# A change to a kernel

A Trainium2 kernel in Tile for eight cores. Each change is traced through the code before it is run; then its result is given, and at the end why.

## The inputs

From the reference program:

~~~python
D_MODEL = 1024
BATCH = 1
SEQ = 2048
DEPTH = 2
CHUNK = 64
N_EVEN = (DEPTH + 1) // 2
N_ODD = DEPTH // 2
A_WIDTH = D_MODEL // 2
A_HEAD_DIM = 128
A_HEADS = A_WIDTH // A_HEAD_DIM
A_SUB = 8
A_NSUB = CHUNK // A_SUB
B_WIDTH = D_MODEL // 2
B_HEAD_DIM = 64
B_HEADS = B_WIDTH // B_HEAD_DIM
B_DECAY_LORA = 64
B_ICL_LORA = 64
B_VRES_LORA = 32
C_WIDTH = D_MODEL
C_BLOCKS = 4
C_BLOCK_DIM = C_WIDTH // C_BLOCKS
C_CONV = 4
C_POW = 8.0
EVEN_SPLITS = (A_WIDTH, 2 * A_WIDTH, 3 * A_WIDTH, 4 * A_WIDTH, 4 * A_WIDTH + B_WIDTH, 4 * A_WIDTH + 2 * B_WIDTH, 4 * A_WIDTH + 3 * B_WIDTH, 4 * A_WIDTH + 4 * B_WIDTH)
EVEN_COLS = 4 * A_WIDTH + 5 * B_WIDTH
ODD_COLS = 2 * C_WIDTH
DEEPNORM_ALPHA = (2.0 * DEPTH) ** 0.25
DEEPNORM_BETA = (8.0 * DEPTH) ** -0.25
LN_EPS = 1e-5
RMS_EPS = 1e-6
B_GN_EPS = B_HEAD_DIM * 1e-5
kernel_name = 'hybrid_hgrn2_rwkv7_rglru_deepnorm_encoder'
_first_inputs = setup_float32
_narrow_inputs = setup_float32
~~~

The reference program's inputs, by name, type and shape, before any split over the cores:

~~~text
x: bfloat16 [1, 2048, 1024]
c: bfloat16 [1, 1024]
ada_w: bfloat16 [2, 1024, 3072]
ada_b: bfloat16 [2, 3072]
ln_g: bfloat16 [2, 1024]
ln_b: bfloat16 [2, 1024]
ev_w_in: bfloat16 [1, 1024, 4608]
ev_w_out: bfloat16 [1, 1024, 1024]
a_lb_logits: bfloat16 [1, 512]
a_norm_g: bfloat16 [1, 512]
b_mu: bfloat16 [1, 5, 512]
b_w0: bfloat16 [1, 512]
b_w1: bfloat16 [1, 512, 64]
b_w2: bfloat16 [1, 64, 512]
b_a0: bfloat16 [1, 512]
b_a1: bfloat16 [1, 512, 64]
b_a2: bfloat16 [1, 64, 512]
b_kk: bfloat16 [1, 512]
b_ka: bfloat16 [1, 512]
b_rk: bfloat16 [1, 8, 64]
b_gn_g: bfloat16 [1, 512]
b_gn_b: bfloat16 [1, 512]
b_vmu: bfloat16 [0, 512]
b_v0: bfloat16 [0, 512]
b_v1: bfloat16 [0, 512, 32]
b_v2: bfloat16 [0, 32, 512]
od_w_in: bfloat16 [1, 1024, 2048]
od_conv_w: bfloat16 [1, 4, 1024]
od_conv_b: bfloat16 [1, 1024]
od_wa: bfloat16 [1, 4, 256, 256]
od_ba: bfloat16 [1, 4, 256]
od_wx: bfloat16 [1, 4, 256, 256]
od_bx: bfloat16 [1, 4, 256]
od_lam: bfloat16 [1, 1024]
od_w_out: bfloat16 [1, 1024, 1024]
~~~

## The kernel

This version passes the check below. Parts that the changes do not touch are left out, as marked.

~~~python
import ml_dtypes
import numpy as np
import concourse.bass as bass
from concourse import mybir
ACT = mybir.ActivationFunctionType
ALU = mybir.AluOpType
AX = mybir.AxisListType
BF = mybir.dt.bfloat16
F32 = mybir.dt.float32
U16 = mybir.dt.uint16
GROUPS = [list(range(8))]
SQRT2 = 2.0 ** 0.5
EXPM05 = float(np.exp(-0.5))
LEVELS_A = (1, 2, 4, 8, 16)
LEVELS_B = (1, 2, 4, 8, 16, 32, 64)
def input_shard_spec():
    ax = ("core_a", "core_b", "hbm")
    r = {"ada_w": (None, None, ax), "ada_b": (None, ax), "b_rk": (None, ax, None), "b_w2": (None, None, ax), "b_a2": (None, None, ax)}
    for nm in ("b_w0", "b_a0", "b_kk", "b_ka", "b_gn_g", "b_gn_b"):
        r[nm] = (None, ax)
    return r
def _constants():
    p = np.arange(128)[:, None]
    f = np.arange(128)[None, :]
    eye = (p == f).astype(np.float32)
    strict = (p < f).astype(np.float32)
    incl = (p <= f).astype(np.float32)
    bd = ((p // 64) == (f // 64)).astype(np.float32)
    bd2 = ((p // 64) == np.arange(2)[None, :]).astype(np.float32)
    eye64 = ((p % 64) == np.arange(64)[None, :]).astype(np.float32)
    c16 = np.concatenate([eye, strict, incl, strict, incl, bd, bd2, eye64], 1)
    ma = []
    s, t = p % 32, np.arange(32)[None, :]
    ma.append(s == t)
    for m in LEVELS_A:
        ma.append(((s // m) % 2 == 0) & (t // m == s // m + 1))
    mb, mbt = [], []
    for m in LEVELS_B:
        up = ((p // m) % 2 == 0) & (f // m == p // m + 1)
        mb.append(up)
        pass
    cu = np.concatenate(ma + mb, 1).astype(np.uint16)
    cf = np.concatenate([eye, np.tile((np.arange(8) % 2)[None, :], (128, 1))], 1).astype(np.float32)
    return c16.astype(ml_dtypes.bfloat16), cu, cf
def kernel(tc, ins, outs):
    nc = tc.nc
    V, S, G, T = nc.vector, nc.scalar, nc.gpsimd, nc.tensor
    pid = nc.partition_id()
    head = pid // 2
    par = pid % 2
    c16n, cun, cfn = _constants()
    def tt(out, a, b, op=ALU.mult, e=None):
        (e or V).tensor_tensor(out=out, in0=a, in1=b, op=op)
    def ts(out, a, s1, s2=None, op0=ALU.mult, op1=ALU.add, e=None):
        if s2 is None:
            (e or V).tensor_scalar(out=out, in0=a, scalar1=s1, scalar2=None, op0=op0)
        else:
            (e or V).tensor_scalar(out=out, in0=a, scalar1=s1, scalar2=s2, op0=op0, op1=op1)
    def stt(out, a, s, b, op0=ALU.mult, op1=ALU.add):
        V.scalar_tensor_tensor(out=out, in0=a, scalar=s, in1=b, op0=op0, op1=op1)
    def act(out, a, f, bias=None, scale=None):
        kw = {}
        if bias is not None:
            kw["bias"] = bias
        if scale is not None:
            kw["scale"] = scale
        S.activation(out=out, in_=a, func=f, **kw)
    from contextlib import ExitStack
    with ExitStack() as es:
        sp = es.enter_context(tc.sbuf_pool(name="sp", bufs=1))
        CLS = [(2064, 13), (4224, 10), (8192, 4), (16384, 4)]
        CLSA = [(2048, 8), (4608, 2)]
        SHARED = ("GT", "hp", "wl", "gAt0", "gAt1", "yc", "yn", "CAH", "cxa", "tr", "sin")
        class Pool:
            def __init__(self, cls, pre):
                self.cls, self.pre = cls, pre
            def tile(self, shape, dt, name=None, tag=None):
                n = 4 if dt == F32 else 2
                for d in shape[1:]:
                    n *= d
                if name in SHARED:
                    flat = sp.tile([128, 512], BF, name=name, tag="c1024", bufs=6)
                    v = flat[0:shape[0], 0:n // 2]
                    v = v.bitcast(dt) if dt != BF else v
                    nm = "abcdef"[:len(shape) - 1]
                    return v.rearrange("p (" + " ".join(nm) + ") -> p " + " ".join(nm), **{a: d for a, d in zip(nm, shape[1:])}) if len(shape) > 2 else v
                if n <= 1024:
                    return sp.tile(list(shape), dt, name=name, **({"tag": tag} if tag else {}))
                for sz, bufs in self.cls:
                    if n <= sz:
                        flat = sp.tile([128, sz // 2], BF, name=name, tag=f"{self.pre}{sz}", bufs=bufs)
                        v = flat[0:shape[0], 0:n // 2]
                        if dt != BF:
                            v = v.bitcast(dt)
                        if len(shape) > 2:
                            nm = "abcdef"[:len(shape) - 1]
                            v = v.rearrange("p (" + " ".join(nm) + ") -> p " + " ".join(nm), **{a: d for a, d in zip(nm, shape[1:])})
                        return v
                raise ValueError((name, n))
        cp = sb = Pool(CLS, "c")
        ap_ = Pool(CLSA, "a")
        pz = es.enter_context(tc.psum_pool(name="pz", bufs=6))
        pa = es.enter_context(tc.psum_pool(name="pa", bufs=2))
        def sml(dt=F32, shape=(128, 512)):
            return pz.tile(list(shape), dt, name="sml", tag="sml")
        def smlA(dt=F32, shape=(128, 512)):
            return pa.tile(list(shape), dt, name="smlA", tag="smlA")
        def big(shape=(128, 512), f=None):
            return [(f or sml)(shape=shape) for _ in range(2)]
        def sa_(shape, dt=BF, name="t"):
            return ap_.tile(list(shape), dt, name=name)
        def st(shape, dt=BF, name="t"):
            return sb.tile(list(shape), dt, name=name)
        ld_ = nc.sync.dma_start
        la_ = nc.scalar.dma_start
        cT = cp.tile([128, 8], BF, name="cT")
        SM1 = cp.tile([14, 128], BF, name="SM1")
        cI = cp.tile([128, 128], BF, name="cI")
        ada = cp.tile([128, 2, 8, 384], BF, name="ada")
        xo = cp.tile([128, 2, 1024], BF, name="xo")
        VR = cp.tile([8, 2, 64], BF, name="VR")
        xs = ins["x"][0].rearrange("(c r p) d -> p c r d", p=128, c=2)
        adw = [ins["ada_w"][l].rearrange("(k p) n -> p k n", p=128) for l in range(2)]
        ld_(out=cT[:], in_=ins["c"][0].rearrange("(k p) -> p k", p=128))
        for h in range(2):
            la_(out=ada[:, 0, 4 * h:4 * h + 4], in_=adw[0][:, 4 * h:4 * h + 4])
        ld_(out=cI[:], in_=nc.inline_tensor(np.ascontiguousarray(c16n[:, 0:128]), name="cid")[:])
        ld_(out=SM1[0:6, :], in_=ins["ada_b"].rearrange("l (g p) -> (l g) p", p=128))
        ld_(out=SM1[6:14, :], in_=ins["b_mu"][0][3:5].rearrange("q (m p) -> (q m) p", p=128))
        ld_(out=VR[0:3], in_=ins["b_mu"][0][0:3, bass.ds(pid * 64, 64)].unsqueeze(1).broadcast_to([3, 2, 64]))
        for i, nm in enumerate(("b_w0", "b_a0", "b_kk", "b_ka")):
            ld_(out=VR[3 + i:4 + i], in_=ins[nm][:, :].unsqueeze(1).broadcast_to([1, 2, 64]))
        ld_(out=VR[7:8], in_=ins["b_rk"][0].unsqueeze(1).broadcast_to([1, 2, 64]))
        for c in range(2):
            la_(out=xo[:, c, :], in_=xs[:, c, bass.ds(pid, 1), :].rearrange("p r d -> p (r d)"))
        wB = cp.tile([128, 8, 4, 64], BF, name="wB")
        wl = cp.tile([128, 4, 2, 64], BF, name="wl")
        wz = cp.tile([128, 8, 512], BF, name="wz")
        lo2 = cp.tile([128, 64], BF, name="lo2")
        c16 = cp.tile([128, c16n.shape[1] - 128], BF, name="c16")
        cf = cp.tile([128, cfn.shape[1]], F32, name="cf")
        cu = cp.tile([128, cun.shape[1]], U16, name="cu")
        ev = ins["ev_w_in"][0].rearrange("(k p) n -> p k n", p=128)
        evB = [ev[:, :, o:o + 512] for o in (2048, 2560, 3072, 4096)]
        evA = ev[:, :, 0:2048].rearrange("p k (q n) -> p k q n", q=4)
        def loads_after_mod0(mo):
            V.tensor_copy(out=wB[0:1, 0, 0, 0:1], in_=mo[0:1, 0:1])
            with tc.manual_schedule(engines={mybir.EngineType.SP}):
                for q in range(3):
                    ld_(out=wB[:, :, q, :], in_=evB[q][:, :, bass.ds(pid * 64, 64)])
        ident = cI[:]
        mask4 = c16[:, 0:512].rearrange("p (a b) -> p a b", a=4)
        bdones = c16[:, 512:640]
        bd2 = c16[:, 640:642]
        eye64 = c16[:, 642:706]
        mA = [cu[:, 32 * i:32 * i + 32] for i in range(6)]
        mB = [cu[:, 192 + 128 * i:192 + 128 * i + 128] for i in range(7)]
        identf = cf[:, 0:128]
        epsc = cp.tile([128, 3], F32, name="epsc")
        G.memset(epsc[:, 0:1], 64e-5)
        G.memset(epsc[:, 1:2], 1e-6)
        G.memset(epsc[:, 2:3], 0.5e-5)
        psm = sml(BF, (128, 16))
        T.transpose(psm[:, 0:14], SM1[:], ident[0:14, 0:14])
        sm1 = cp.tile([128, 14], BF, name="sm1")
        V.tensor_copy(out=sm1[:], in_=psm[:, 0:14])
        adab = sm1[:, 0:6].rearrange("p (l g) -> p l g", l=2)
        muz = sm1[:, 6:14].rearrange("p (q m) -> p q m", q=2)
        cth = cp.tile([128, 8], F32, name="cth")
        cond = cp.tile([128, 8], BF, name="cond")
        act(cth[:], cT[:], ACT.Tanh, scale=0.5)
        stt(cth[:], cth[:], 1.0, cT[:], op0=ALU.add, op1=ALU.mult)
        ts(cond[:], cth[:], 0.5)
        mods = [None, None]
        def modulation(l):
            pm = sml(shape=(128, 4))
            for i in range(3):
                for k in range(8):
                    T.matmul(pm[:, i:i + 1], lhsT=ada[:, l, k, 128 * i:128 * i + 128], rhs=cond[:, k:k + 1], start=(k == 0), stop=(k == 7))
            mo = cp.tile([128, 4], F32, name=f"mo{l}")
            V.memset(mo[:, 3:4], 0.0)
            tt(mo[:, 0:3], pm[:, 0:3], adab[:, l, :], ALU.add)
            if l == 0:
                loads_after_mod0(mo)
            me = cp.tile([128, 8, 4], F32, name=f"me{l}")
            with tc.collective(replica_groups=GROUPS, shared_outs=[me[:]], sems=1) as cc:
                inc = cc.remote_dma_broadcast_einops(me[:], mo[:], remote_sem=cc.sems[0], repeat="R p f -> S p R f")
                cc.wait_inc(cc.sems[0], inc, acquire=[me[:]])
            md = cp.tile([128, 24], F32, name=f"md{l}")
            V.tensor_copy(out=md[:].rearrange("p (r i) -> p r i", i=3), in_=me[:, :, 0:3])
            ts(md[:, 8:24], md[:, 8:24], 1.0, op0=ALU.add)
            mods[l] = md
            return md
        md = modulation(0)
        hTo = cp.tile([128, 8, 2, 128], BF, name="hTo")
        pxs = []
        for h in range(2):
            px = sml(BF, (128, 4, 2, 128))
            for kk in range(4):
                for c in range(2):
                    T.transpose(px[:, kk, c, :], xo[:, c, 128 * (4 * h + kk):128 * (4 * h + kk) + 128], ident)
            for kk in range(4):
                k = 4 * h + kk
                if kk % 2:
                    act(hTo[:, k], px[:, kk], ACT.Identity, scale=md[:, 8 + k:9 + k], bias=md[:, k:k + 1])
                else:
                    ts(hTo[:, k], px[:, kk], md[:, 8 + k:9 + k], md[:, k:k + 1])
        HH = [cp.tile([128, 2, 8, 2, 2, 128], BF, name=f"H{q}") for q in range(2)]
        H = [HH[q // 2][:, q % 2] for q in range(4)]
        with tc.collective(replica_groups=GROUPS, shared_outs=[h[:] for h in H], sems=4) as cc:
            for q in range(4):
                inc = cc.remote_dma_broadcast_einops(
                    H[q][:].rearrange("p r k c t -> p r (k c t)"), hTo[:, 2 * q:2 * q + 2].rearrange("p k c t -> p (k c t)"),
                    remote_sem=cc.sems[q], repeat="R p f -> S p R f")
                cc.wait_inc(cc.sems[q], inc, acquire=[H[q][:]])
        wA = cp.tile([128, 8, 4, 128], BF, name="wA")
        gnb = cp.tile([128, 2, 64], BF, name="gnb")
        ang = cp.tile([128, 128], BF, name="ang")
        SM2 = cp.tile([80, 128], BF, name="SM2")
        wo = [cp.tile([128, 8, 1024], BF, name="wo0"), None]
        lnr = cp.tile([128, 2, 2, 1024], BF, name="lnr")
        V.tensor_copy(out=wB[0:1, 0, 3, 0:1], in_=hTo[0:1, 7, 0, 0:1])
        with tc.manual_schedule(engines={mybir.EngineType.SP}):
            ld_(out=wB[:, :, 3, :], in_=evB[3][:, :, bass.ds(pid * 64, 64)])
            ld_(out=wl[:, :, 0, :], in_=ins["b_w1"][0].rearrange("(m p) n -> p m n", p=128))
            ld_(out=wl[:, :, 1, :], in_=ins["b_a1"][0].rearrange("(m p) n -> p m n", p=128))
# ... lines 227 to 242 left out
        U = []
        def bproj(grp):
            P = [big() for _ in grp]
            PH = None
# ... lines 247 to 252 left out
            if grp[0] == 0:
                PH = smlA(shape=(128, 4))
# ... lines 255 to 257 left out
            for i, q in enumerate(grp):
                if q < 3:
# ... lines 260 to 264 left out
                    U.append(u)
                else:
                    gth = st([128, 1024], F32, name="gth")
                    for n in range(2):
# ... lines 269 to 272 left out
        wl1 = cp.tile([128, 2, 4, 2, 64], BF, name="wl1")
# ... lines 274 to 276 left out
        PEQ = {mybir.EngineType.PE}
        with tc.manual_schedule(engines=PEQ):
# ... lines 279 to 281 left out
            vf = cp.tile([128, 8], F32, name="vf")
# ... lines 283 to 298 left out
        hall = st([128, 8, 2, 2, 128], name="hall")
        with tc.collective(replica_groups=GROUPS, shared_outs=[hall[:]], sems=1) as cc:
            inc = cc.remote_dma_broadcast_einops(hall[:].rearrange("p r j c t -> p r (j c t)"), hp[:].rearrange("p j c t -> p (j c t)"),
                                                 remote_sem=cc.sems[0], repeat="R p f -> S p R f")
            cc.wait_inc(cc.sems[0], inc, acquire=[hall[:]])
        V.tensor_copy(out=wo[0][0:1, 0, 0:1], in_=hp[0:1, 0, 0, 0:1])
        with tc.manual_schedule(engines={mybir.EngineType.SP}):
            ld_(out=wo[0][:], in_=ins["ev_w_out"][0].rearrange("(k p) n -> p k n", p=128))
            for l in range(2):
                for i, nm in enumerate(("ln_g", "ln_b")):
                    ld_(out=lnr[:, l, i, :], in_=ins[nm][l].unsqueeze(0).broadcast_to([128, 1024]))
        om = cp.tile([128, 3], F32, name="om")
# ... lines 311 to 319 left out
        nkk = cp.tile([128, 1], F32, name="nkk")
# ... lines 321 to 338 left out
        cvf = cp.tile([128, 10, 8], F32, name="cvf")
        V.tensor_copy(out=cvf[:].rearrange("p a b -> p (a b)"), in_=psc[:])
        hb = cp.tile([128, 2, 8], F32, name="hb")
        ts(hb[:], cvf[:, 5:7, :], 0.5)
        sp4 = cp.tile([128, 8], F32, name="sp4")
        sa = cp.tile([128, 8], F32, name="sa")
        nsp4 = cp.tile([128, 8], F32, name="nsp4")
# ... lines 346 to 352 left out
        ts(sp4[:], sp4[:], 4.0)
        with tc.manual_schedule(engines=PEQ):
            qh = sa_([128, 8, 128], name="qh")
            q0 = sa_([128, 8, 128], name="q0")
# ... lines 357 to 361 left out
            for n in range(2):
                sl = slice(512 * n, 512 * n + 512)
                for qi in range(2):
# ... lines 365 to 368 left out
                    if qi:
                        act(fA[:, sl], pp[:], ACT.Tanh, scale=0.5)
                    else:
                        act(q0f[:, sl], pp[:], ACT.Copy)
            ts(khf, fA[:], -0.5, 0.5)
# ... lines 374 to 384 left out
        half = cp.tile([128, 4], F32, name="half")
# ... lines 386 to 399 left out
        with tc.manual_schedule(engines=PEQ):
            iA = sa_([128, 8, 128], name="iA")
            gA = sa_([128, 8, 128], name="gA")
            for rh in range(4):
# ... lines 404 to 408 left out
                gAt = sb.tile([128, 2, 128], F32, name=f"gAt{rh % 2}", tag=f"gAt{rh % 2}")
# ... lines 410 to 415 left out
        rst = cp.tile([128, 8, 128], BF, name="rst")
# ... lines 417 to 421 left out
        cm = cp.tile([128, 8], F32, name="cm")
        V.tensor_copy(out=cm[:], in_=Bc[:, :, 63])
        gs_ = cp.tile([128, 8], F32, name="gs_")
# ... lines 425 to 432 left out
        ec0 = cp.tile([128, 1], F32, name="ec0")
        act(ec0[:], cm[:, 0:1], ACT.Exp)
        ecn = cp.tile([128, 8], F32, name="ecn")
# ... lines 436 to 442 left out
        AR = st([128, 8, 2, 128], name="AR")
        Bt = st([128, 8, 128], name="Bt")
        Kt = st([128, 8, 128], name="Kt")
        def jt(t):
            return t[:].rearrange("p (j t) -> p j t", j=8)
# ... lines 448 to 455 left out
        VG = st([128, 8, 2, 2, 64], name="VG")
# ... lines 457 to 463 left out
        RW = st([128, 2, 8, 2, 64], name="RW")
        TBK = st([128, 8, 2, 2, 64], name="TBK")
# ... lines 466 to 477 left out
        bs = cp.tile([128, 8, 2], F32, name="bs")
        V.tensor_copy(out=bs[:], in_=pbn[:])
        SC = st([128, 2, 8, 4, 128], name="SC")
        SCf = SC[:].rearrange("p c j q t -> p (c j) q t")
        strict, incl = mask4[:, 0:1, :].broadcast_to([128, 4, 128]), mask4[:, 1:2, :].broadcast_to([128, 4, 128])
        def score(ty):
            for g in range(4):
                gl = slice(4 * g, 4 * g + 4)
                ps = sml(shape=(128, 4, 128))
                for i in range(4):
                    j, pr = 4 * (g % 2) + i, slice(64 * (g // 2), 64 * (g // 2) + 64)
                    T.matmul(ps[:, i, :], lhsT=(Bt, Kt)[ty // 2][pr, j, :], rhs=AR[pr, j, ty % 2, :], start=True, stop=True)
                if ty % 2:
                    act(SCf[:, gl, ty, :], ps[:], ACT.Copy)
                    tt(SCf[:, gl, ty, :], SCf[:, gl, ty, :], incl, e=G)
                else:
                    tt(SCf[:, gl, ty, :], ps[:], strict)
        score(0)
        Y = st([128, 16, 128], name="Y")
        X = st([128, 16, 128], name="X")
        Q = st([128, 16, 128], name="Q")
# ... lines 499 to 501 left out
        for g in range(4):
            gl = slice(4 * g, 4 * g + 4)
            V.copy_predicated(out=Y[:, gl], mask=mB[0].unsqueeze(1).broadcast_to([128, 4, 128]), data=SCf[:, gl, 0, :])
            px = sml(BF, (128, 4, 128))
            for i in range(4):
                T.transpose(px[:, i, :], Y[:, 4 * g + i, :], ident)
            act(X[:, gl], px[:], ACT.Copy)
        def after_level(lv):
            if lv == 1:
                score(2)
            if lv == 2:
                mv_()
            if lv == 3:
                score(1)
            if lv == 4:
                score(3)
        def mv_():
            for c in range(2):
                pv = sml(shape=(128, 8, 64))
                for j in range(8):
                    T.matmul(pv[:, j, :], lhsT=SC[:, c, j, 2, :], rhs=VG[:, j, 0, c, :], start=True, stop=True)
                act(RW[:, c, :, 1, :], pv[:], ACT.Copy)
# ... lines 524 to 526 left out
        def gnw(i):
            return gnb[:, i, :].unsqueeze(1).unsqueeze(1).broadcast_to([128, 2, 8, 64])
        def gn_prep():
            tt(P1[:], gnw(0), gv, e=G)
            tt(P2[:], VG[:, :, 0].rearrange("p j c n -> p c j n"), bs[:].rearrange("p j c -> p c j").unsqueeze(3).broadcast_to([128, 2, 8, 64]), e=G)
            tt(P2[:], P2[:], gnw(1), ALU.add, e=G)
            tt(P2[:], P2[:], gv, e=G)
        def halves(t, m, odd):
            return t.rearrange("p (b two m) -> p b two m", two=2, m=m)[:, :, odd, :]
        def halves4(t, m, odd):
            return t.rearrange("p g (b two m) -> p g b two m", two=2, m=m)[:, :, :, odd, :]
        for lv in range(1, 7):
# ... lines 539 to 545 left out
            for g in range(4):
                gl = slice(4 * g, 4 * g + 4)
                py = sml(shape=(128, 4, 64 // m, m))
                for i in range(4):
                    T.matmul(py[:, i], lhsT=Q[:, 4 * g + i, :], rhs=halves(Y[:, 4 * g + i, :], m, 1), start=True, stop=True)
                V.copy_predicated(out=halves4(Y[:, gl], m, 1), mask=halves(mB[lv], m, 1).unsqueeze(1).broadcast_to([128, 4, 64 // m, m]), data=py[:])
            if lv < 6:
                m2 = 2 * m
                for g in range(4):
# ... lines 555 to 558 left out
                    if g % 2:
                        V.tensor_copy(out=halves4(X[:, gl], m2, 0), in_=px[:])
                    else:
                        act(halves4(X[:, gl], m2, 0), px[:], ACT.Copy)
            after_level(lv)
# ... lines 564 to 573 left out
        WZ = st([128, 16, 2, 64], name="WZ")
# ... lines 575 to 580 left out
        GT = st([128, 8, 64], name="GT")
        GH = st([128, 8, 64], F32, name="GH")
# ... lines 583 to 604 left out
        SBb = cp.tile([128, 8, 2, 64], BF, name="SBb")
        SBa = cp.tile([128, 8, 128], BF, name="SBa")
        for c in range(2):
            py = sml(shape=(128, 8, 64))
            pr = slice(64 * c, 64 * c + 64)
            for j in range(8):
# ... lines 611 to 617 left out
                if j < 7:
                    stt(Sall[pr, j + 1, :], pst[pr, :], gs_[pr, j:j + 1], GH[pr, j, :])
                else:
                    stt(T0[:], pst[pr, :], gs_[pr, j:j + 1], GH[pr, j, :])
                    psh = sml(shape=(128, 64))
# ... lines 623 to 626 left out
            s1 = cp.tile([128, 8], F32, name=f"s1{c}")
            s2 = cp.tile([128, 8], F32, name=f"s2{c}")
            m2 = cp.tile([128, 8], F32, name=f"m2{c}")
# ... lines 630 to 636 left out
            yc = sb.tile([128, 8, 64], BF, name="yc", tag="yc")
            yn = sb.tile([128, 8, 64], BF, name="yn", tag="yn")
            def bc(t):
                return t[:].unsqueeze(2).broadcast_to([128, 8, 64])
# ... lines 641 to 646 left out
        PT = sa_([128, 8, 128], name="PT")
        G.memset(PT[:], 0.0)
        def dscore(kk_, qq_, mask):
            pd = smlA(shape=(128, 8, 32))
            for r in range(8):
                for b in range(4):
                    T.matmul(pd[32 * b:32 * b + 32, r, :], lhsT=kk_[:, r, 32 * b:32 * b + 32], rhs=qq_[:, r, 32 * b:32 * b + 32], start=True, stop=True)
            V.copy_predicated(out=DGb[:], mask=mask.unsqueeze(1).broadcast_to([128, 8, 32]), data=pd[:])
        dscore(khA, q0, mA[0])
        D = fA[:]
        poff = None
        for li, m in enumerate((1, 2, 4, 8, 16, 32, 64)):
            nb = 1024 // (2 * m)
            if m <= 16:
                dscore(khA, qh, mA[li + 1])
            else:
                if poff is None:
                    poff = big((128, 4, 128), smlA)
# ... lines 665 to 673 left out
            Dn = ap_.tile([128, nb], F32, name=f"Dn{m}")
            tt(Dn[:], Dv[:, :, 0], Dv[:, :, 1])
            D = Dn[:]
# ... lines 677 to 684 left out
        KT = sa_([128, 8, 128], name="KT")
# ... lines 686 to 692 left out
        SL = sa_([128, 9, 128], F32, name="SL")
        G.memset(SL[:, 0, :], 0.0)
        cD = cp.tile([128, 9], F32, name="cD")
        flag = cp.tile([128, 1], F32, name="flag")
        V.tensor_copy(out=flag[:], in_=cf[:, bass.ds(pid + 128, 1)])
        V.tensor_copy(out=cD[:, 0:1], in_=flag[:])
        for r in range(8):
# ... lines 700 to 703 left out
        sall = sa_([128, 8, 128], name="sall")
        with tc.collective(replica_groups=GROUPS, shared_outs=[sall[:]], sems=1) as cc:
            inc = cc.remote_dma_broadcast_einops(sall[:], sfin[:], remote_sem=cc.sems[0], repeat="R p f -> S p R f")
            cc.wait_inc(cc.sems[0], inc, acquire=[sall[:]])
        sin = sa_([128, 128], F32, name="sin")
        V.tensor_copy(out=sin[:], in_=sall[:, bass.ds(head * 2, 1), :].rearrange("p r n -> p (r n)"))
# ... lines 710 to 719 left out
        os_ = cp.tile([128, 8], F32, name="os_")
# ... lines 721 to 723 left out
        on = sa_([128, 8, 128], name="on")
# ... lines 725 to 728 left out
        DW = st([128, 8, 4, 128], name="DW")
# ... lines 730 to 734 left out
        for i in range(2):
            w = cp.tile([128, 8, 1024], BF, name=f"w1{i}")
            nc.sync.dma_start(out=w[:], in_=ins["od_w_in"][0].rearrange("(k p) n -> p k n", p=128)[:, :, 1024 * i:1024 * i + 1024])
            w1.append(w)
        wo[1] = cp.tile([128, 8, 1024], BF, name="wo1")
        nc.sync.dma_start(out=wo[1][:], in_=ins["od_w_out"][0].rearrange("(k p) n -> p k n", p=128))
        wg = cp.tile([128, 2, 8, 256], BF, name="wg")
        for i, nm in enumerate(("od_wa", "od_wx")):
            nc.sync.dma_start(out=wg[:, i], in_=ins[nm][0].rearrange("g (m p) n -> p (g m) n", p=128))
        for l in range(1, 2):
            gb = big(f=smlA)
# ... lines 746 to 752 left out
        RCa = cp.tile([128, 8, 128], BF, name="RCa")
        RCb = cp.tile([128, 2, 8, 64], BF, name="RCb")
        with tc.collective(replica_groups=GROUPS, shared_outs=[RCa[:]], sems=1) as cc:
            inc = cc.remote_dma_broadcast_einops(RCa[:], SBa[:], remote_sem=cc.sems[0], rearrange="R p S f -> S p R f")
            cc.wait_inc(cc.sems[0], inc, acquire=[RCa[:]])
        with tc.collective(replica_groups=GROUPS, shared_outs=[RCb[:]], sems=1) as cc:
            inc = cc.remote_dma_broadcast_einops(RCb[:], SBb[:], remote_sem=cc.sems[0], rearrange="R p S c f -> S p c R f")
            cc.wait_inc(cc.sems[0], inc, acquire=[RCb[:]])
        def outproj(mix, xin, l, korder, each=None):
            py = [big() for _ in range(2)]
            for c in range(2):
                for n in range(2):
                    T.matmul(py[c][n][:], lhsT=ident, rhs=xin[:, c, 512 * n:512 * n + 512], start=True, stop=False)
            for k in korder:
                if each is not None:
                    each(k)
                for c in range(2):
                    for n in range(2):
                        T.matmul(py[c][n][:], lhsT=mix(k, c), rhs=wo[l][:, k, 512 * n:512 * n + 512], start=False, stop=(k == korder[-1]))
            return py
        def lnorm(py, l, xn, done=None):
            st6 = sb.tile([128, 2, 2, 6], F32, name="st6", tag="st6")
            mv = sb.tile([128, 2, 3], F32, name="mv", tag="mv")
            for c in range(2):
                for n in range(2):
                    V.bn_stats(out=st6[:, c, n, :], in_=py[c][n][:])
                V.bn_aggr(out=mv[:, c, 0:2], in_=st6[:, c].rearrange("p a b -> p (a b)"))
                act(mv[:, c, 1:2], mv[:, c, 1:2], ACT.Ln, bias=epsc[:, 2:3])
                act(mv[:, c, 1:2], mv[:, c, 1:2], ACT.Exp, scale=-0.5)
                stt(mv[:, c, 2:3], mv[:, c, 0:1], -1.0, mv[:, c, 1:2], op0=ALU.mult, op1=ALU.mult)
                act(xn[:, c, 0:512], py[c][0][:], ACT.Identity, scale=mv[:, c, 1:2], bias=mv[:, c, 2:3])
                ts(xn[:, c, 512:1024], py[c][1][:], mv[:, c, 0:1], mv[:, c, 1:2], op0=ALU.subtract, op1=ALU.mult)
                if done is not None:
                    done(c)
        mixT = st([128, 8, 2, 128], name="mixT")
        for kh_ in range(2):
            pt = sml(BF, (128, 4, 2, 128))
            for kk in range(4):
                for c in range(2):
                    if kh_ == 0:
                        src = RCa[:, 2 * kk + c, :]
                        T.transpose(pt[:, kk, c, :], src, ident)
                    else:
                        src = RCb[:, c, 2 * kk:2 * kk + 2, :].rearrange("p r f -> p (r f)")
                        T.transpose(pt[:, kk, c, :], src, ident)
            V.tensor_copy(out=mixT[:, 4 * kh_:4 * kh_ + 4, 0], in_=pt[:, :, 0])
            act(mixT[:, 4 * kh_:4 * kh_ + 4, 1], pt[:, :, 1], ACT.Copy)
        xn0 = st([128, 2, 1024], name="xn0")
        S.preload_act_table_set("natural_log_exp_and_others")
        lnorm(outproj(lambda k, c: mixT[:, k, c, :], xo, 0, range(8)), 0, xn0)
        a1 = cp.tile([128, 2, 8], F32, name="a1")
        tt(a1[:, 0, :], cv[:, 8, :], mods[1][:, 8:16])
        tt(a1[:, 1, :], cv[:, 9, :], mods[1][:, 8:16])
        tt(a1[:, 1, :], a1[:, 1, :], mods[1][:, 0:8], ALU.add)
        h1 = st([128, 8, 2, 131], name="h1")
        for kh_ in range(2):
            pt = sml(BF, (128, 4, 2, 128))
            for kk in range(4):
                for c in range(2):
                    T.transpose(pt[:, kk, c, :], xn0[:, c, 128 * (4 * kh_ + kk):128 * (4 * kh_ + kk) + 128], ident)
            for kk in range(4):
                k = 4 * kh_ + kk
                if kk % 2:
                    act(h1[:, k, :, 3:131], pt[:, kk], ACT.Identity, scale=a1[:, 0, k:k + 1], bias=a1[:, 1, k:k + 1])
                else:
                    ts(h1[:, k, :, 3:131], pt[:, kk], a1[:, 0, k:k + 1], a1[:, 1, k:k + 1])
        tail = st([128, 8, 2, 3], name="tail")
        V.tensor_copy(out=tail[:], in_=h1[:, :, :, 128:131])
        tr = st([128, 8, 48], name="tr")
        with tc.collective(replica_groups=GROUPS, shared_outs=[tr[:]], sems=1) as cc:
            inc = cc.remote_dma_broadcast_einops(tr[:], tail[:].rearrange("p m c f -> p (m c f)"), remote_sem=cc.sems[0], repeat="R p f -> S p R f")
            cc.wait_inc(cc.sems[0], inc, acquire=[tr[:]])
        HL = st([128, 17, 8, 3], name="HL")
        G.memset(HL[:, 0], 0.0)
        trv = tr[:].rearrange("p r (m c f) -> p r m c f", m=8, c=2)
        for c in range(2):
            V.tensor_copy(out=HL[:, 1 + 8 * c:9 + 8 * c], in_=trv[:, :, :, c, :])
        for c in range(2):
            V.tensor_copy(out=h1[:, :, c, 0:3], in_=HL[:, bass.ds(pid + 8 * c, 1)].rearrange("p r m f -> p (r m) f"))
        x1 = st([128, 2, 1024], name="x1")
        tt(x1[:], xn0[:], lnr[:, 0, 0, :].unsqueeze(1).broadcast_to([128, 2, 1024]), e=G)
        tt(x1[:], x1[:], lnr[:, 0, 1, :].unsqueeze(1).broadcast_to([128, 2, 1024]), ALU.add, e=G)
        XC = st([128, 8, 2, 132], name="XC")
        xcb = st([128, 8, 256], name="xcb")
        g1t = st([128, 8, 256], name="g1t")
        sg = st([128, 8, 256], name="sg")
        thg = st([128, 2, 8, 256], F32, name="thg")
        avT = st([128, 2, 8, 256], F32, name="avT")
        av, Tt = avT[:, 0], avT[:, 1]
        hs = st([128, 8, 256], F32, name="hs")
        a2 = hs
        gx = st([128, 8, 256], name="gx")
        ssum = cp.tile([128, 8, 2], F32, name="ssum")
        def proj(m0):
            pt = sml(shape=(128, 2, 256))
            for mm in range(2):
                m = m0 + mm
                for k in range(8):
                    T.matmul(pt[:, mm, :], lhsT=w1[m // 8][:, k, 128 * (m % 8):128 * (m % 8) + 128], rhs=h1[:, k, :, 3:131], start=(k == 0), stop=(k == 7))
            return pt
        def xproj(g):
            pt = proj(2 * g)
            act(XC[:, 2 * g:2 * g + 2, :, 3:131], pt[:].rearrange("p m (c t) -> p m c t", c=2), ACT.Copy)
        def halo():
            ph = smlA(shape=(128, 8, 2, 3))
            for m in range(8):
                for k in range(8):
                    T.matmul(ph[:, m], lhsT=w1[0][:, k, 128 * m:128 * m + 128], rhs=h1[:, k, :, 0:3], start=(k == 0), stop=(k == 7))
            V.tensor_copy(out=XC[:, :, :, 0:3], in_=ph[:])
        def gates(g):
            gl = slice(2 * g, 2 * g + 2)
            pc = sml(shape=(128, 2, 2, 128))
            for m_ in range(2):
                m = 2 * g + m_
                for kk in range(4):
                    T.matmul(pc[:, m_], lhsT=DW[:, m, kk, :], rhs=XC[:, m, :, kk:kk + 128], start=(kk == 0), stop=(kk == 3))
            for m_ in range(2):
                m = 2 * g + m_
                ts(xcb[:, m, :], pc[:, m_].rearrange("p c t -> p (c t)"), cvf[:, 4, m:m + 1], op0=ALU.add)
            for i in range(2):
                pgt = (sml, smlA)[i](shape=(128, 2, 256))
                for mo in range(2):
                    for mi in range(2):
                        T.matmul(pgt[:, mo, :], lhsT=wg[:, i, 2 * g + mi, 128 * mo:128 * mo + 128], rhs=xcb[:, 2 * g + mi, :], start=(mi == 0), stop=(mi == 1))
                for mo in range(2):
                    m = 2 * g + mo
                    act(thg[:, i, m, :], pgt[:, mo, :], ACT.Tanh, scale=0.5, bias=hb[:, i, m:m + 1])
                    if i == 0:
                        act(av[:, m, :], thg[:, 0, m, :], ACT.Exp, scale=nsp4[:, m:m + 1], bias=nsp4[:, m:m + 1])
                        act(Tt[:, m, :], thg[:, 0, m, :], ACT.Tanh, scale=sp4[:, m:m + 1], bias=sp4[:, m:m + 1])
            tt(a2[:, gl], av[:, gl], av[:, gl], e=G)
            V.tensor_reduce(out=ssum[:, gl], in_=thg[:, 0, gl].rearrange("p m (c t) -> p m c t", c=2), axis=AX.X, op=ALU.add)
            stt(Tt[:, gl], a2[:, gl], 1.0, Tt[:, gl], op0=ALU.add, op1=ALU.mult)
            stt(gx[:, gl], thg[:, 1, gl], 1.0, xcb[:, gl], op0=ALU.add, op1=ALU.mult)
        def gproj(g):
            pt = proj(8 + 2 * g)
            ml = slice(2 * g, 2 * g + 2)
            act(g1t[:, ml], pt[:], ACT.Tanh, scale=0.5)
            stt(sg[:, ml], g1t[:, ml], 1.0, pt[:], op0=ALU.add, op1=ALU.mult)
        with tc.manual_schedule(engines=PEQ):
            xproj(0)
            xproj(1)
            xproj(2)
            halo()
            gates(0)
            xproj(3)
            gates(1)
            gproj(0)
            gates(2)
            gproj(1)
            gates(3)
            gproj(2)
            gproj(3)
        a4 = av.rearrange("p m (c t) -> p m c t", c=2)
        u4 = Tt.rearrange("p m (c t) -> p m c t", c=2)
        as_ = cp.tile([128, 8, 2], F32, name="as_")
        V.tensor_copy(out=as_[:], in_=a4[:, :, :, 0])
        V.memset(a4[:, :, :, 0], 0.0)
        h4 = hs[:].rearrange("p m (c t) -> p m c t", c=2)
        def scan(g):
            gl = slice(2 * g, 2 * g + 2)
            V.tensor_tensor_scan(out=hs[:, gl].rearrange("p m t -> p (m t)"), data0=av[:, gl].rearrange("p m t -> p (m t)"),
                                 data1=Tt[:, gl].rearrange("p m t -> p (m t)"), initial=0.0, op0=ALU.mult, op1=ALU.add)
        for h in range(2):
            hl = slice(4 * h, 4 * h + 4)
            act(Tt[:, hl], Tt[:, hl], ACT.Sqrt, scale=0.25)
            for g in (2 * h, 2 * h + 1):
                gl = slice(2 * g, 2 * g + 2)
                tt(Tt[:, gl], Tt[:, gl], gx[:, gl])
                scan(g)
        cxo = cp.tile([128, 8, 2, 2], F32, name="cxo")
        ts(ssum[:], ssum[:], 128.0, op0=ALU.add)
        tt(ssum[:], ssum[:], nsp4[:].unsqueeze(2).broadcast_to([128, 8, 2]))
        act(cxo[:, :, :, 0], ssum[:], ACT.Exp)
        V.tensor_copy(out=cxo[:, :, :, 1], in_=h4[:, :, :, 127])
        cxa = cp.tile([128, 8, 32], F32, name="cxa")
        with tc.collective(replica_groups=GROUPS, shared_outs=[cxa[:]], sems=1) as cc:
            inc = cc.remote_dma_broadcast_einops(cxa[:], cxo[:].rearrange("p m c q -> p (m c q)"), remote_sem=cc.sems[0], repeat="R p f -> S p R f")
            cc.wait_inc(cc.sems[0], inc, acquire=[cxa[:]])
        cxv = cxa[:].rearrange("p r (m c q) -> p q m c r", m=8, c=2)
        CAH = cp.tile([128, 2, 8, 2, 8], F32, name="CAH")
        for q in range(2):
            for c in range(2):
                V.tensor_copy(out=CAH[:, q, :, c, :], in_=cxv[:, q, :, c, :])
        V.memset(CAH[:, 0, :, 0, 0:1], 0.0)
        PHs = cp.tile([128, 8, 17], F32, name="PHs")
        V.memset(PHs[:, :, 0:1], 0.0)
        PHo = cp.tile([128, 8, 16], F32, name="PHo")
        V.tensor_tensor_scan(out=PHo[:].rearrange("p m s -> p (m s)"), data0=CAH[:, 0].rearrange("p m c r -> p (m c r)"),
                             data1=CAH[:, 1].rearrange("p m c r -> p (m c r)"), initial=0.0, op0=ALU.mult, op1=ALU.add)
        V.tensor_copy(out=PHs[:, :, 1:17], in_=PHo[:])
        hin = cp.tile([128, 8, 2], F32, name="hin")
        for c in range(2):
            V.tensor_copy(out=hin[:, :, c:c + 1], in_=PHs[:, :, bass.ds(pid + 8 * c, 1)])
        tt(hin[:], hin[:], as_[:])
        tt(u4[:, :, :, 0], u4[:, :, :, 0], hin[:], ALU.add)
        mix1 = st([128, 8, 2, 128], name="mix1")
        def gated(k):
            if k % 2 == 0:
                g, gl = k // 2, slice(k, k + 2)
                scan(g)
                tt(mix1[:, gl].rearrange("p m c t -> p m (c t)"), hs[:, gl], sg[:, gl])
        xn1 = st([128, 2, 1024], name="xn1")
        S.preload_act_table_set("natural_log_exp_and_others")
        py1 = outproj(lambda k, c: mix1[:, k, c, :], x1, 1, range(8), gated)
        OA = [cp.tile([128, 8, 1024], BF, name=f"OA{c}") for c in range(2)]
        od = outs[0][0].rearrange("(c r p) d -> p c r d", c=2, p=128)
        def done(c):
            tt(xn1[:, c, :], xn1[:, c, :], lnr[:, 1, 0, :])
            tt(xn1[:, c, :], xn1[:, c, :], lnr[:, 1, 1, :], ALU.add)
        lnorm(py1, 1, xn1, done)
        for c in range(2):
            with tc.collective(replica_groups=GROUPS, shared_outs=[OA[c][:]], sems=1) as cc:
                inc = cc.remote_dma_broadcast_einops(OA[c][:], xn1[:, c, :], remote_sem=cc.sems[0], repeat="R p f -> S p R f")
                cc.wait_inc(cc.sems[0], inc, acquire=[OA[c][:]])
            for hh in range(2):
                nc.sync.dma_start(out=od[:, c, 4 * hh:4 * hh + 4, :], in_=OA[c][:, 4 * hh:4 * hh + 4, :])
~~~

## The check

Each version is built for the chip and then run in the instruction-level simulator with its race detector on. The run must end, and the outputs must be finite and agree with the reference within bounds. A version can fail by a data race, a semaphore race, a deadlock, NaN or inf, wrong values, a read of memory that it has not written, or a refusal by the build. The simulator fills memory that was never written with NaN and refuses most reads of bytes that still belong to an earlier tile. Tile gives a tile its slot at its first write; tiles of one tag take their slots in the order in which the code first writes them, while other ready work may be reordered; a deadlock over slots is found when the kernel is built.

## Change 1, to the kernel above

~~~diff
--- before.py
+++ after.py
@@ -2,6 +2,8 @@
 import numpy as np
 import concourse.bass as bass
 from concourse import mybir
+from concourse.libnrt import PhysicalAddress, get_dma_mask_from_physical
+from concourse.replica_groups import logical_to_physical_core_id
 ACT = mybir.ActivationFunctionType
 ALU = mybir.AluOpType
 AX = mybir.AxisListType
@@ -955,15 +957,28 @@
         xn1 = st([128, 2, 1024], name="xn1")
         S.preload_act_table_set("natural_log_exp_and_others")
         py1 = outproj(lambda k, c: mix1[:, k, c, :], x1, 1, range(8), gated)
-        OA = [cp.tile([128, 8, 1024], BF, name=f"OA{c}") for c in range(2)]
+        OA = [cp.tile([128, 7, 1024], BF, name=f"OA{c}") for c in range(2)]
         od = outs[0][0].rearrange("(c r p) d -> p c r d", c=2, p=128)
         def done(c):
             tt(xn1[:, c, :], xn1[:, c, :], lnr[:, 1, 0, :])
             tt(xn1[:, c, :], xn1[:, c, :], lnr[:, 1, 1, :], ALU.add)
         lnorm(py1, 1, xn1, done)
-        for c in range(2):
-            with tc.collective(replica_groups=GROUPS, shared_outs=[OA[c][:]], sems=1) as cc:
-                inc = cc.remote_dma_broadcast_einops(OA[c][:], xn1[:, c, :], remote_sem=cc.sems[0], repeat="R p f -> S p R f")
-                cc.wait_inc(cc.sems[0], inc, acquire=[OA[c][:]])
-            for hh in range(2):
-                nc.sync.dma_start(out=od[:, c, 4 * hh:4 * hh + 4, :], in_=OA[c][:, 4 * hh:4 * hh + 4, :])
+        with tc.collective(replica_groups=GROUPS, shared_outs=[OA[0][:], OA[1][:]], sems=2) as cc:
+            for arm in tc.SwitchCoreId([mybir.EngineType.Pool]):
+                rank = arm.logical % 8
+                phys = [logical_to_physical_core_id(arm.logical - rank + r, arm.node_id_4) for r in range(8)]
+                if rank == 0:
+                    cc.wait_entry_barrier(synchronizes=[OA[0][:], OA[1][:]])
+                    for c in range(2):
+                        need = sum(bin(get_dma_mask_from_physical(phys[r], phys[0])).count("1") for r in range(1, 8))
+                        cc.wait_inc(cc.sems[c], need, acquire=[OA[c][:]])
+                else:
+                    to = PhysicalAddress.from_phys(phys[0], node_id=arm.node_id_4)
+                    mask = get_dma_mask_from_physical(phys[rank], phys[0])
+                    for c in range(2):
+                        cc.remote_dma(OA[c][:, rank - 1, :], xn1[:, c, :], remote_sem=cc.sems[c], pid=to.pnc, routing_id=to.rid, dma_engine_mask=mask)
+        with tc.If(pid == 0):
+            for c in range(2):
+                nc.sync.dma_start(out=od[:, c, 0, :], in_=xn1[:, c, :])
+                for h0, h1_ in ((0, 4), (4, 7)):
+                    nc.sync.dma_start(out=od[:, c, 1 + h0:1 + h1_, :], in_=OA[c][:, h0:h1_, :])
~~~

### Trace

1. The diff in order.
   - Imports: `PhysicalAddress`, `get_dma_mask_from_physical` and `logical_to_physical_core_id`. No memory is touched.
   - `OA[c]`: shape `[128, 8, 1024]` becomes `[128, 7, 1024]` bf16.
   - The two broadcast collectives, one per `c` with one semaphore each, become one collective with `sems=2` and both `OA` tiles as `shared_outs`.
   - A Pool-side switch by core: rank 0 waits, and ranks 1 to 7 each send two slices of `xn1` to core 0.
   - The stores go under `tc.If(pid == 0)`: row block 0 from `xn1`, blocks 1 to 7 from `OA`.

2. Space and tags. The old `OA` takes 8·1024·2 = 16384 bytes per partition. The new one takes 7·1024·2 = 14336. `Pool.tile` picks the first class with `n <= sz`: 14336 exceeds 8192 and is at most 16384, so the tag is still `c16384` with four buffers. The flat slot is still 16384 bytes and `flat[0:128, 0:7168]` views its front. The slot size and slot count do not change, so the space total does not move.

3. Indices at the destination. Rank 1 writes `OA[c][:, 0, :]`, rank 4 writes `OA[c][:, 3, :]` and rank 7 writes `OA[c][:, 6, :]`. These are seven disjoint runs of 1024 elements, and they cover all of `OA`. Do two senders share bytes? No, since `rank - 1` is distinct. Does the source match? `xn1[:, c, :]` is `[128, 1024]`, as is the destination slice.

4. Indices at the store. `od` has dims `p c r d`. Block 0 comes from `xn1[:, c, :]`, which is `[128, 1024]` against `od[:, c, 0, :]`. The pair `(0, 4)` gives `od` 1:5 from `OA` 0:4, and `(4, 7)` gives `od` 5:8 from `OA` 4:7. Output block r therefore comes from `OA` index r-1, which rank r wrote. For r = 1, 4, 5 and 7 the `OA` indices are 0, 3, 4 and 6. The input uses the same meaning of r: `xs[:, c, bass.ds(pid, 1), :]`. Off-by-one closed.

5. Does `rank` agree with `pid`? `rank = arm.logical % 8`, and `GROUPS` is one group 0 to 7. `phys` is built from `arm.logical - rank + r`, the base of the group plus r, so `phys[0]` is the core whose rank is 0. The kernel loads x by `pid` and the earlier gathers place rank r in slot r. The same numbering makes `pid == 0` the core that received the data.

6. Semaphore counts. A sender uses `get_dma_mask_from_physical(phys[rank], phys[0])` and passes it as `dma_engine_mask`. The receiver sums the set bits of that same call over r = 1 to 7, with the arguments in the same order. The Trainium skill's DMA page says each participating engine's last descriptor adds one to the semaphore after that engine's data has landed. If each sender's mask had m bits, the total would be 7m per `c`, and `need` is the same sum even when masks differ in width. The wait is for the full total, so no partial arrival can satisfy it.

7. Can a different increment meet the wait? That page warns that two transfers sharing one semaphore can fill an intermediate count. Seven senders share `cc.sems[c]`, but the wait asks for all their increments together. The `c = 0` and `c = 1` transfers use `sems[0]` and `sems[1]`, so a fast second slice cannot complete the first wait. That suspicion closes on `remote_sem=cc.sems[c]`.

8. Entry ordering. May a sender write `OA` on core 0 while its slot still belongs to an earlier tile there? Rank 0 calls `cc.wait_entry_barrier(synchronizes=[...])`; the else arm prints no such call and goes directly to `cc.remote_dma`. The old code printed none before `remote_dma_broadcast_einops` either, so that sending call took the readiness wait inside the collective. Whether `cc.remote_dma` does the same is not printed. The explicit call on the one rank that never sends fits a design in which a send includes the wait and a non-sender must take its share itself. No printed line shows a missing wait.

9. Hang test. Rank 0 waits for readiness and then for two totals; ranks 1 to 7 wait for nothing that rank 0 produces after its waits. Every rank enters the same `tc.collective`, so ready signals are not conditional on the arm. No cycle appears.

10. Reads of `xn1`. `lnorm(py1, 1, xn1, done)` finishes both `c` before the collective. `done` runs two Vector ops per `c`, and Tile sees `xn1` as an operand of the remote DMA and of the store. Both new uses are reads, so the Pool sends and the SP stores need no order between them. No later line writes `xn1`.

11. Reads of `OA`. On rank 0 `wait_inc(..., acquire=[OA[c][:]])` precedes the store in program order, and Tile orders the SP DMA after the acquire. On ranks 1 to 7 local `OA` is never filled, but `tc.If(pid == 0)` keeps those cores from reading it. So there is no unwritten read. DMA operands are SBUF and DRAM with matching bf16 dtype, legal for SP.

12. Output on ranks 1 to 7. Before, every core stored all eight blocks to its `od`; now only core 0 does. Is the result of the other cores compared? The printed lines state no output placement. If each replica were compared, unwritten DRAM would show as NaN there. If the first core's output stands for the result, core 0 writes all 2·8 blocks. The printed lines do not settle this, and it is the largest residual risk.

13. Left-out lines such as `bproj` feed earlier stages that this change does not alter, so they decide nothing here.

14. Weighing. Shapes, slots, row mapping and increment totals all agree. The riskiest new access is the remote write into `OA[c][:, rank - 1, :]`. Its arrival is closed by the `wait_inc` with `need`, and its start rests on the collective's entry readiness. The doubt about replicas is possible but unsupported by any line. The forecast is a pass, with unwritten outputs on other cores as the likeliest alternative.

Verdict before the run: it passes the check (chance of passing: 66 in 100).

### Result

The version passed the check.

## Why change 1 passed

A near version read memory that it had not written, or went out of bounds:

~~~text
concourse.bass_interp.WorkerFailure: Worker process crashed during simulation: 3 (exit code 1), 4 (exit code 1), 6 (exit code 1), 7 (exit code 1), 8 (exit code 1)
Worker 3 raised RuntimeError: Attempt to read data for sbuf tensor OA0_2708 (id: 181) accessed memory that's potentially conflicting with
- w11_2092 (line 93, id: 147)
(The other workers' errors are in this exception's `raised`, and on stderr.)
~~~

From that version to this one:

~~~diff
--- before.py
+++ after.py
@@ -978,6 +978,7 @@
                     for c in range(2):
                         cc.remote_dma(OA[c][:, rank - 1, :], xn1[:, c, :], remote_sem=cc.sems[c], pid=to.pnc, routing_id=to.rid, dma_engine_mask=mask)
-        for c in range(2):
-            nc.sync.dma_start(out=od[:, c, 0, :], in_=xn1[:, c, :])
-            for h0, h1_ in ((0, 4), (4, 7)):
-                nc.sync.dma_start(out=od[:, c, 1 + h0:1 + h1_, :], in_=OA[c][:, h0:h1_, :])
+        with tc.If(pid == 0):
+            for c in range(2):
+                nc.sync.dma_start(out=od[:, c, 0, :], in_=xn1[:, c, :])
+                for h0, h1_ in ((0, 4), (4, 7)):
+                    nc.sync.dma_start(out=od[:, c, 1 + h0:1 + h1_, :], in_=OA[c][:, h0:h1_, :])
~~~

The change makes `OA` a buffer that only core 0 receives: ranks 1 to 7 send to `phys[0]`, and nothing fills their own `OA`. The easiest place to break was therefore the store that follows, because one program runs on all eight cores. `with tc.If(pid == 0):` keeps it right.

The near version differs only in lacking that line, so every core read `OA[c]`. Its worker 3 was refused on `OA0_2708`, whose bytes still conflicted with `w11_2092`. Both tiles are 14336 or 16384 bytes per partition and so share the tag `c16384` with four buffers; on a core that receives nothing, the slot still holds the weight tile. The rule, that most reads of bytes that still belong to an earlier tile are refused, comes from the stated check, and the message shows it for this read.

On core 0 the seven senders fill indices 0 to 6 of `OA[c]`. `cc.wait_inc(cc.sems[c], need, acquire=[OA[c][:]])` executes nothing itself. It makes later reads of `OA[c]`, here the SP stores, wait for all seven senders' increments. Separate semaphores keep the two `c` apart, and `rank - 1` keeps the writes disjoint. The simulator pass does not show behaviour on the chip: not run.

The trace in hindsight. The forecast was right. Step 11 decided it: local `OA` is unfilled on ranks 1 to 7 and `tc.If(pid == 0)` keeps those cores from reading it, which is exactly the near version's failure.

Step 9 is false in "Rank 0 waits for readiness and then for two totals": `cc.wait_inc` holds no engine by default, and only later accesses to `OA[c]`, and the end of the kernel, wait for that `c`'s count.

Step 8 rested on a guess that `cc.remote_dma` includes the readiness wait, and step 12 left open whether other cores' outputs are compared. The pass shows that neither doubt fails this check; on a chip both are not run. Step 14 named the remote write as riskiest, though the near run broke at the store.

To carry over. When a broadcast to all cores becomes a gather to one, check that every later read of the gathered tile is restricted to the receiving core, since on the others its slot may still hold an earlier tile.
